# A change to a kernel

A Trainium2 kernel in raw Bass. Each change is traced through the code before it is run; then its result is given, and at the end why.

## The inputs

From the reference program:

~~~python
D_MODEL = 2048
BATCH = 1
SEQ = 256
DEPTH = 1
M_HEADS = 4
M_HEAD_DIM = 256
M_WIDTH = M_HEADS * M_HEAD_DIM
M_CHUNK = 64
M_CONV = 4
A_HEADS = 8
A_HEAD_DIM = 128
A_WIDTH = A_HEADS * A_HEAD_DIM
MOBA_BLOCK = 256
MOBA_TOPK = 3
Q_CHUNK = 16
REL_BUCKETS = 32
REL_MAX_DIST = 128
N_GROUPS = 4
EXP_PER_GROUP = 8
N_EXPERTS = N_GROUPS * EXP_PER_GROUP
TOP_K_IN_GROUP = 2
D_FF_EXPERT = 256
N_BRANCH = 2
RMS_EPS = 1e-6
LN_EPS = 1e-5
IN_COLS = 4 * M_WIDTH + 2 * M_HEADS + 3 * A_WIDTH + N_BRANCH * D_MODEL
kernel_name = 'hybrid_mlstm_moba_hmoe'
_drawn_inputs = setup_inputs
def setup_inputs(seed: int = 0) -> dict:
    key = jax.random.key(seed)
    ks = jax.random.split(key, 20)
    f32 = jnp.float32
    def nrm(k, shape, scale):
        return jax.random.normal(k, shape, f32) * scale
    i_bias = nrm(ks[4], (DEPTH, M_HEADS), 0.1)
    f_bias = jnp.linspace(3.0, 6.0, M_HEADS, dtype=f32)[None, :] + nrm(ks[5], (DEPTH, M_HEADS), 0.1)
    return {
        'x': nrm(ks[0], (BATCH, SEQ, D_MODEL), 1.0),
        'norm1_g': 1.0 + nrm(ks[1], (DEPTH, D_MODEL), 0.02),
        'w_in': nrm(ks[2], (DEPTH, D_MODEL, IN_COLS), D_MODEL ** -0.5),
        'conv_w': nrm(ks[3], (DEPTH, M_CONV, 2 * M_WIDTH), M_CONV ** -0.5),
        'if_bias': jnp.concatenate([i_bias, f_bias], axis=-1),
        'mnorm_g': 1.0 + nrm(ks[6], (DEPTH, M_WIDTH), 0.02),
        'w_branch_m': nrm(ks[7], (DEPTH, M_WIDTH, D_MODEL), M_WIDTH ** -0.5),
        'w_branch_a': nrm(ks[8], (DEPTH, A_WIDTH, D_MODEL), A_WIDTH ** -0.5),
        'w_out': nrm(ks[9], (DEPTH, D_MODEL, D_MODEL), D_MODEL ** -0.5),
        'rel_bias': nrm(ks[10], (REL_BUCKETS, A_HEADS), 0.5),
        'norm2_g': 1.0 + nrm(ks[11], (DEPTH, D_MODEL), 0.02),
        'w_grp': nrm(ks[12], (DEPTH, D_MODEL, N_GROUPS), D_MODEL ** -0.5),
        'b_grp': nrm(ks[13], (DEPTH, N_GROUPS), 0.01),
        'w_exp': nrm(ks[14], (DEPTH, D_MODEL, N_EXPERTS), D_MODEL ** -0.5),
        'b_exp': nrm(ks[15], (DEPTH, N_EXPERTS), 0.01),
        'w1': nrm(ks[16], (DEPTH, N_EXPERTS, D_MODEL, D_FF_EXPERT), D_MODEL ** -0.5),
        'w3': nrm(ks[17], (DEPTH, N_EXPERTS, D_MODEL, D_FF_EXPERT), D_MODEL ** -0.5),
        'w2': nrm(ks[18], (DEPTH, N_EXPERTS, D_FF_EXPERT, D_MODEL), D_FF_EXPERT ** -0.5),
        'final_g': 1.0 + nrm(ks[19], (D_MODEL,), 0.02),
    }
def setup_inputs(seed=0):
    import zlib
    import numpy as np
    out = dict(_drawn_inputs(seed))
    spreads = {}
    factors = {'mnorm_g': 3.285, 'b_grp': 4.928, 'b_exp': 11.581, 'final_g': 8.509, 'norm2_g': 2.76}
    for name, (base, spread) in spreads.items():
        noise = np.random.default_rng([zlib.crc32(name.encode()), seed]).standard_normal(out[name].shape)
        drawn = base * np.exp(spread * noise) if base else spread * noise
        out[name] = __import__('jax').numpy.asarray(drawn.astype(out[name].dtype))
    for name, factor in factors.items():
        out[name] = (out[name] * factor).astype(out[name].dtype)
    return out
~~~

## The kernel

This version passes the check below. Parts that the changes do not touch are left out, as marked.

~~~python
from contextlib import ExitStack, contextmanager
import numpy as np
import concourse.bass as bass
from concourse import mybir
F32 = mybir.dt.float32
F32R = mybir.dt.float32r
I32 = mybir.dt.int32
ALU = mybir.AluOpType
ACT = mybir.ActivationFunctionType
AX = mybir.AxisListType
ds = bass.ds
P = 128
T = 256
TT = T // P
D = 2048
DC = D // P
M_HEADS, M_DIM = 4, 256
# ... lines 18 to 22 left out
GROUPS, PER_GROUP = 4, 8
EXPERTS = GROUPS * PER_GROUP
# ... lines 25 to 27 left out
MASKED = -1e30
# ... lines 29 to 33 left out
UNIT = 256
# ... lines 35 to 47 left out
UNITS_OUT = D // UNIT
# ... lines 49 to 54 left out
UNITS = UNIT_OUT + UNITS_OUT
# ... lines 56 to 60 left out
N_PAIRS = EXPERTS // 2
# ... lines 62 to 74 left out
def first_unit(i, u):
    return isinstance(i, int) and i == 0 and u == 0
def last_unit(i, u):
    return isinstance(i, int) and i > 0 and u == 1
class Steps:
    def __init__(self, eng, sem):
        self.eng, self.sem, self.n, self.loops = eng, sem, 0, []
    def done(self, ins):
        ins.then_inc(self.sem, 1)
        self.n += 1
        value = self.n
        for i, per in self.loops:
            value = i * per + value
        self.eng.wait_ge(self.sem, value)
    @contextmanager
    def loop(self, start, end, per):
        entered = self.n
        with self.eng.Fori(start, end) as i:
# ... lines 93 to 97 left out
        self.n = entered + (end - start) * per
def layer(nc, x, norm1_g, w_in, conv_w, if_bias, mnorm_g, w_branch_m, w_branch_a, w_out, rel_bias,
          norm2_g, w_grp, b_grp, w_exp, b_exp, w1, w3, w2, final_g, onehot, out):
    ctx = ExitStack()
    with ctx:
        place = {"at": 2048, "end": 229 * 1000}
        def sb(name, shape, dt=F32, at=None):
# ... lines 105 to 108 left out
            assert where + size <= place["end"], (name, where + size)
            return nc.alloc_sbuf_tensor_at(name, shape, dt, offset=where)
        def sem(name):
            return ctx.enter_context(nc.semaphore(name))
        KB = 1024
# ... lines 114 to 132 left out
        AT_W2 = (place["end"] - 16 * KB) // 32 * 32
# ... lines 134 to 140 left out
        ident = sb("ident", [P, P])
        ones = sb("ones", [P, P])
        upto = sb("upto", [P, P])
        before = sb("before", [P, P])
# ... lines 145 to 148 left out
        stat = sb("stat", [P, 64])
# ... lines 150 to 165 left out
        AT_CONV = place["at"]
# ... lines 167 to 188 left out
        x2u = sb("x2u", [P, 2, TT, UNIT], at=AT_CONV + 12 * KB)
        x2T = sb("x2T", [P, 2, 2, T], at=AT_CONV + 16 * KB)
# ... lines 191 to 194 left out
        fold_r = sb("fold_r", [P, GROUPS + EXPERTS], at=AT_CONV + 6400)
        lgT = sb("lgT", [P, T], at=AT_CONV + 6656)
        place["at"] = AT_PHASE + 2 * KB + 256
        brt = sb("brt", [P, GROUPS + EXPERTS])
        sq2 = sb("sq2", [P, TT, UNITS_OUT])
        lr = sb("lr", [P, TT, GROUPS + EXPERTS])
        iota_e = sb("iota_e", [P, EXPERTS])
# ... lines 202 to 205 left out
        rt = sb("rt", [P, 5, TT, EXPERTS])
        sc = sb("sc", [P, 12, TT])
        table = sb("table", [P, 2, EXPERTS])
        oh = sb("oh", [P, TT, 2, EXPERTS])
        mk = sb("mk", [P, TT, EXPERTS], F32R)
        wt = sb("wt", [P, TT, EXPERTS])
        rank = sb("rank", [P, TT, EXPERTS])
# ... lines 213 to 215 left out
        pos = sb("pos", [P, TT, EXPERTS])
        starts = sb("starts", [P, EXPERTS, CHUNKS])
        starts_i = sb("starts_i", [1, EXPERTS, CHUNKS], I32)
# ... lines 219 to 221 left out
        rms_diag = sb("rms_diag", [P, TT, P])
# ... lines 223 to 240 left out
        ps = ctx.enter_context(nc.psum_tensor("ps", [P, 8, 512], F32))
        rev_dram = nc.dram_tensor("rev_dram", (A_HEADS, REV), F32, kind="Internal").ap()
        x_loaded = [sem("x_loaded_0"), sem("x_loaded_1")]
        par_loaded, late_loaded = sem("par_loaded"), sem("late_params_loaded")
        ident_ready, consts = sem("ident_ready"), sem("consts_ready")
        raw_loaded = [sem(f"raw_loaded{i}") for i in range(RAW)]
        rounded, split, used, acc_free = sem("rounded"), sem("split"), sem("used"), sem("acc_free")
        dve_s, pool_s = sem("dve_step"), sem("pool_step")
        squares, normed, turned, hi_ready, bank_free, first_rounded = (sem(n) for n in (
            "squares", "normed", "turned", "hi_ready", "bank_free", "first_weights_half_rounded"))
        param_turned, param_ready, wif_hi, wif_ready = (sem(n) for n in (
            "param_turned", "param_ready", "wif_hi", "wif_ready"))
        rev_summed, rev_ready, rev_stored, flip_loaded = (sem(n) for n in (
            "rev_summed", "rev_ready", "rev_stored", "bias_loaded"))
        conv_ready, conv_sig, first_tap, silu_done = (sem(n) for n in (
            "conv_ready", "conv_sigmoid", "first_tap", "silu_done"))
        if_products, if_copied, if_summed, absf_ready, expf_ready, onef_ready, lnf_ready, ls_ready, cum_summed, aa_ready = (
 sem(n) for n in ("if_products", "if_copied", "if_summed", "absf_ready", "expf_ready", "onef_ready", "lnf_ready",
                             "ls_ready", "cum_summed", "aa_ready"))
        aa_turned, aaT_ready, aa_spread, negM_ready, negM_turned, negMT_ready, mt_ready, expm_ready = (
            sem(n) for n in ("aa_turned", "aaT_ready", "aa_spread", "negM_ready", "negM_turned",
                             "negMT_ready", "mt_ready", "expm_ready"))
        o_ready, staged = sem("o_sigmoid_ready"), sem("staged")
        logits, scores, decay_arg, decay_exp = (sem(n) for n in (
            "logits_summed", "scores_summed", "decay_arg", "decay_exp"))
        negmax, prob_exp, prob_ready, scored_ready = (sem(n) for n in (
            "negmax_ready", "prob_exp", "prob_ready", "scored_ready"))
        prob_turned, num_summed, probT_ready, hm_ready, ha_summed, hm_turned, br_hi, br_lo = (
            sem(n) for n in ("prob_turned", "num_summed", "probT_ready", "hm_ready", "ha_summed",
                             "hm_turned", "branch_hi", "branch_lo"))
        root_go, root_done, gate_sig, y_sum, y_hi, y_ready = (sem(n) for n in (
            "root_go", "root_done", "gate_sigmoid", "y_sum", "y_hi", "y_ready"))
        x2_loaded, x2_ready, moe_par, iotas = (sem(n) for n in (
            "x2_loaded", "x2_ready", "expert_params_loaded", "iotas_ready"))
        squares2, x2_turned, x2T_ready, routed, wrt_ready = (sem(n) for n in (
            "squares2", "x2_turned", "x2T_ready", "router_summed", "router_weights_ready"))
        x2hi_ready, x2lo_ready = sem("x2hi_ready"), sem("x2lo_ready")
        lg_summed, lg_ready = sem("logits_by_expert_summed"), sem("logits_by_expert_copied")
        gexp_go, gexp_done, mk_ready, rank_summed, sel_ready, xg_summed, xg_act, xg_dve, tab_ready = (
            sem(n) for n in ("group_exp_go", "group_exp_done", "chosen_ready", "rank_summed",
                             "selection_ready", "gathered", "gathered_even", "gathered_odd",
                             "table_ready"))
        w13_loaded = [[sem(f"{w}_loaded_{h}") for h in ("first", "second")] for w in ("w1", "w3")]
        w2_loaded = [sem(f"w2_loaded{slot}") for slot in range(2)]
        w2_last = [sem(f"w2_last_piece{n}_loaded") for n in range(4)]
        w2_fourteenth = [sem(f"w2_pair14_piece{n}_loaded") for n in range(4)]
        xe_ready, h_parts, sg_ready, hid_ready, hid_turned, hidT_ready, y_summed, ys_ready = (
# ... lines 288 to 293 stand in the diff
        mix_ready, mix_turned, slots_ready, scattered, added, ys_rounded = (sem(n) for n in (
            "mix_ready", "mix_turned", "slots_ready", "scattered", "added", "ye_rounded"))
        fing_loaded, squares3, squares_total, out_stored, x2g_ready = (sem(n) for n in (
            "final_g_loaded", "squares3", "squares_total", "out_stored", "x2g_ready"))
        out_left = [sem("out_left_0"), sem("out_left_1")]
        out_right = [sem("out_right_0"), sem("out_right_1")]
        dve_x = sem("dve_expert_step")
        win_v = w_in.rearrange("(h k p) n -> p h k n", h=2, p=P)
        wout_v = w_out.rearrange("(h k p) n -> p h k n", h=2, p=P)
        wbm_v = w_branch_m.rearrange("(k p) n -> p k n", p=P)
        wba_v = w_branch_a.rearrange("(k p) n -> p k n", p=P)
        x_v = x.rearrange("(t p) d -> p t d", p=P)
        out_v = out.rearrange("(t p) d -> p t d", p=P)
        w1_v = w1.rearrange("e (p c) f -> p e c f", c=DC)
        w3_v = w3.rearrange("e (p c) f -> p e c f", c=DC)
        w2_v = w2.rearrange("e (p j) n -> p e j n", p=P)
        def group_place(g):
            return g % 4 // 2, g // 4 * 2 + g % 2
        def halves_sum(bank):
            return bank.rearrange("p (a n) -> p n a", a=2)
        tail_groups = [(0, 0), (1, 0), (0, 1), (1, 1), (0, 2), (1, 2), (0, 3), (1, 3)]
        tail_banks = (6, 7, 0, 1)
        LAST_COLUMNS = 5
        DVE_SQUARES = (0, 7)
        LAST = N_PAIRS - 1
        def gather_bank(c):
            return (c + 2) % 8 if c < 14 else c - 12
        def by_most(eng, experts):
            eng.wait_ge(tab_ready, 1)
# ... lines 323 to 329 left out
        def passes(eng, chunks, steps=None, per=0):
# ... lines 331 to 340 left out
        def _(sp):
# ... lines 342 to 379 left out
            with sp.Fori(1, UNITS_OUT // 2) as i:
# ... lines 381 to 386 left out
            def load_steps(b, e, w, first, end, loaded):
                sp.dma_start(w13[b][:, w, first:end], (w1_v, w3_v)[w][:, e, first:end]).then_inc(loaded, 16)
# ... lines 389 to 402 left out
            sp.wait_ge(x2lo_ready, UNITS_OUT)
# ... lines 404 to 468 left out
            def load_final_g(chunks):
                sp.wait_ge(xe_ready, EXPERTS * chunks)
# ... lines 471 to 473 left out
            for t, first, end, ready, count in ((1, 0, 1, out_left[1], 1), (1, 1, 2, out_left[1], 2), (0, 0, 2, out_left[0], 1),
                                                (1, 2, 4, out_right[1], 2), (0, 2, 4, out_right[0], 2)):
                cols = slice(first * quarter, end * quarter)
# ... lines 477 to 480 left out
        def _(pool):
# ... lines 482 to 485 left out
            steps.done(pool.memset(ident[:], 0.0))
            pool.affine_select(out=ident[:], in_=ident[:], compare_op=ALU.not_equal, fill=1.0, base=0,
# ... lines 488 to 498 left out
            choose(mask_ts, ALU.is_ge, MASKED, 0, [[-1, P]], 1)
            choose(mask_st, ALU.is_ge, MASKED, 0, [[1, P]], -1)
            choose(pick, ALU.not_equal, 1.0, 0, [[-1, M_HEADS], [0, P]], 1).then_inc(consts, 1)
            def root(col, n, turn):
                pool.wait_ge(root_go, turn)
                pool.tensor_tensor(stat[:, col:col + n], stat[:, col:col + n], power[:, 0:n], ALU.pow).then_inc(root_done, 1)
# ... lines 505 to 521 left out
            pool.wait_ge(x2_ready, UNITS_OUT + 1)
            pool.iota(iota_e[:], pattern=[[1, EXPERTS]], base=-SLOTS, channel_multiplier=0,
# ... lines 524 to 537 left out
        def _(act):
# ... lines 539 to 542 left out
            for t in range(TT):
                act.wait_ge(x_loaded[t], 16)
                act.activation(xsq[:, t, 0:D // 2], xin[:, t, 0:D // 2], ACT.Square,
                               accum_out=stat[:, t:t + 1]).then_inc(squares, 1)
            def round_half(q, turn, half):
# ... lines 548 to 550 left out
                act.activation(wsplit[:, q % 2, :, 0], wraw[:, q % RAW], ACT.Copy).then_inc(rounded, 1)
# ... lines 552 to 555 left out
            for g in range(DC // 2):
                if g == 0:
                    act.wait_ge(raw_loaded[0], 16)
                    act.activation(wsplit[:, 0, 0:HALF_K // 2, 0], wraw[:, 0, 0:HALF_K // 2], ACT.Copy).then_inc(first_rounded, 1)
                    act.activation(wsplit[:, 0, HALF_K // 2:, 0], wraw[:, 0, HALF_K // 2:], ACT.Copy).then_inc(rounded, 1)
# ... lines 561 to 564 left out
                for c in range(2):
                    act.activation(act_split[:, 2 * g + c, 0], ps[:, g, c * T:(c + 1) * T], ACT.Copy,
                                   scale=params[:, G1_ROW + 2 * g + c:G1_ROW + 2 * g + c + 1]).then_inc(hi_ready, 1)
# ... lines 568 to 573 left out
            def conv_pair(i):
                for u in range(2):
# ... lines 576 to 582 left out
                    for b in range(2):
                        last = act.activation(conv[:, u, b], pre[:, b, 0:T], ACT.Copy,
                                              scale=params[:, ds(i * 4 + (CONV_ROW + 2 * u + b), 1)])
# ... lines 586 to 589 left out
            act.activation(wif[:, :, 0], wif_raw[:], ACT.Copy).then_inc(wif_hi, 1)
# ... lines 591 to 597 left out
            act.activation(lsg[:], lsg[:], ACT.Exp, scale=-1.0).then_inc(expf_ready, 1)
# ... lines 599 to 610 left out
            act.activation(expm[:], expm[:], ACT.Exp, scale=-1.0).then_inc(expm_ready, 1)
            round_one(UNIT_VA, 5, UNITS_VA // 2 - 1)
            with act.Fori(0, M_HEADS) as i:
# ... lines 614 to 620 left out
                for a in range(2):
                    act.wait_ge(negmax, i * 2 + (a + 1))
                    act.activation(prob[:, a, 0:P], prob[:, a, 0:P], ACT.Exp,
                                   bias=stat[:, 8 + 2 * a:9 + 2 * a], accum_out=stat[:, 12 + 2 * a:13 + 2 * a])
                    act.activation(prob[:, a, P:REV], prob[:, a, P:REV], ACT.Exp,
                                   bias=stat[:, 9 + 2 * a:10 + 2 * a],
                                   accum_out=stat[:, 13 + 2 * a:14 + 2 * a]).then_inc(prob_exp, 1)
                for q in range(4, 8):
                    ahead(q)
                for a in range(2):
                    act.wait_ge(ha_summed, i * 2 + (a + 2))
                    act.activation(br_split[:, ds(i * 2 + (8 + a), 1), 0], ps[:, 4 + a, 0:T], ACT.Copy).then_inc(br_hi, 1)
                act.wait_ge(hm_turned, i + 2)
                for c in range(2):
                    act.activation(br_split[:, ds(i * 2 + c, 1), 0], ps[:, 6, c * T:(c + 1) * T], ACT.Copy,
                                   scale=params[:, ds(i * 2 + (MN_ROW + c), 1)]).then_inc(br_hi, 1)
# ... lines 637 to 643 left out
            def y_round(n):
                act.wait_ge(y_sum, n + 2)
                act.activation(act_split[:, ds(n * 2, 2), 0], bsum[:, 0], ACT.Copy).then_inc(y_hi, 1)
            def branch_pair(i):
                for u in range(2):
                    round_one(UNIT_BRANCH, 2 * u + 3, i)
                    if not first_unit(i, u):
                        y_round(i * 2 + (u - 1))
                    round_one(UNIT_BRANCH, 2 * u + 4, i)
            branch_pair(0)
            with act.Fori(1, UNITS_BRANCH // 2) as i:
                branch_pair(i)
            y_round(UNITS_BRANCH - 1)
            act.dma_start(wrt[:, :, 0:GROUPS], w_grp.rearrange("(c p) n -> p c n", p=P)).then_inc(moe_par, 16)
            act.dma_start(wrt[:, :, GROUPS:GROUPS + EXPERTS], w_exp.rearrange("(c p) n -> p c n", p=P)).then_inc(moe_par, 16)
            act.dma_start(brt[:, 0:GROUPS], b_grp.partition_broadcast(P)).then_inc(moe_par, 16)
            act.dma_start(brt[:, GROUPS:], b_exp.partition_broadcast(P)).then_inc(moe_par, 16)
            def x2T_copy(u, n):
                act.wait_ge(x2_turned, n + 1)
                act.activation(x2T[:, u], ps[:, u], ACT.Copy).then_inc(x2T_ready, 1)
            def out_unit(i, u, end=False):
                n = i * 2 + u
                cols = ds(i * (2 * UNIT) + u * UNIT, UNIT)
                if not (end and u == 1):
                    round_one(UNIT_OUT, 2 * u + 3, i)
                if not first_unit(i, u):
                    x2T_copy(1 - u, n - 1)
                if not end:
# ... lines 672 to 678 stand in the diff
                if not first_unit(i, u):
                    act.wait_ge(squares2, n)
                for t in range(TT):
                    last = act.activation(sqs[:, t], x2u[:, u, t], ACT.Square, accum_out=sq2[:, t, ds(n, 1)])
                last.then_inc(squares2, 1)
            for u in range(2):
                out_unit(0, u)
            with act.Fori(1, UNITS_OUT // 2 - 1) as i:
                for u in range(2):
# ... lines 688 to 693 stand in the diff
                                      accum_out=sc[:, 2, t:t + 1])
            last.then_inc(gexp_done, 1)
            act.wait_ge(gexp_go, 2)
            act.activation(sc[:, 6], sc[:, 5], ACT.Exp).then_inc(gexp_done, 1)
            for c in range(0, DC, 2):
                act.wait_ge(xg_summed, c + 1)
                act.activation(xg[:, c, 0:PAIRS], ps[:, gather_bank(c)], ACT.Copy, scale=g2T[:, c:c + 1]).then_inc(xg_act, 1)
            def silu_and_turn(s):
                act.wait_ge(h_parts, s * PARTS + 3)
                act.wait_ge(slots_ready, s + 2)
                act.wait_ge(hid_ready, s + 1)
                act.activation(sg[:], ps[:, 0, 0:FF], ACT.Sigmoid, scale=slot_rms[:, 0:1]).then_inc(sg_ready, 1)
                act.wait_ge(hid_turned, s + 2)
                act.wait_ge(y_summed, s * 4 + 1)
                act.activation(hidT[:].rearrange("p f n -> p (f n)"), ps[:, 1, 0:FC * P], ACT.Copy).then_inc(hidT_ready, 1)
                act.wait_ge(scattered, s * GROUPS_OUT + 1)
            def ys_round(s, n, end):
                act.wait_ge(y_summed, s * 4 + (end + 1))
                act.activation(ys_hi[:, n * 512:end * 512], ps[:, 2 + n:2 + end].rearrange("p a n -> p (a n)"),
                               ACT.Copy).then_inc(ys_rounded, 1)
            def experts(chunks):
                act.activation(spare[:], ident[:, 0:1], ACT.Sigmoid)
                act.wait_ge(x2_whole, TT)
                with act.Fori(0, N_PAIRS if chunks > 1 else LAST) as i:
                    with passes(act, chunks) as c:
                        s = i * chunks + c
                        silu_and_turn(s)
                        ys_round(s, 0, 2)
# ... lines 722 to 740 left out
            act.wait_ge(root_done, M_HEADS + 4)
            act.wait_ge(x2g_ready, LAST_COLUMNS)
            act.wait_ge(squares3, GROUPS_OUT)
            def scaled(t, cols):
                return act.activation(fin[:, t, cols], x2g[:, t, cols], ACT.Copy, scale=stat[:, 42 + t:43 + t])
# ... lines 746 to 748 left out
        def _(pe):
            pe.wait_ge(ident_ready, 1)
            for n in range(WARM):
                pe.matmul(ps[:, 6, 0:P], ident[:], ident[:], start=True, stop=True)
# ... lines 753 to 762 left out
            pe.transpose(ps[:, 7, P:P + PARAM_ROWS], param_rows[:], ident[0:PARAM_ROWS, 0:PARAM_ROWS]).then_inc(param_turned, 1)
# ... lines 764 to 848 left out
            for t in range(TT):
                last = pe.transpose(ps[0:M_HEADS, 6, t * P:(t + 1) * P], aa[:, t], ident[:])
# ... lines 851 to 859 left out
            for t in range(TT):
                last = pe.transpose(ps[0:M_HEADS, 7, t * P:(t + 1) * P], negM[:, t], ident[:])
            last.then_inc(negM_turned, 1)
            with pe.Fori(0, M_HEADS) as i:
# ... lines 864 to 881 left out
                for a in range(2):
                    pe.wait_ge(prob_ready, i * 2 + (a + 1))
                    for c in range(3):
                        last = pe.transpose(ps[:, 4 + a, c * P:(c + 1) * P], prob[:, a, c * P:(c + 1) * P], ident[:])
# ... lines 886 to 897 left out
                    pe.matmul(ps[:, 4 + a, 0:T], v_h[:, 0], probT[:, a, 0:T], start=True, stop=False)
                    pe.matmul(ps[:, 4 + a, P:T], v_h[:, 1], probT[:, a, T:REV], start=False, stop=True).then_inc(ha_summed, 1)
                pe.wait_ge(hm_ready, i + 1)
                for c in range(2):
                    for t in range(TT):
                        last = pe.transpose(ps[:, 6, c * T + t * P:c * T + (t + 1) * P], hm[:, t, c * P:(c + 1) * P], ident[:])
                last.then_inc(hm_turned, 1)
                gate_half(6)
                gate_half(7)
            pe.wait_ge(br_lo, M_HEADS + 1)
            def branch_pair(i):
                for q in range(PAIR_HALVES):
                    pe.wait_ge(split, i * PAIR_HALVES + (2 * UNIT_BRANCH + q + 1))
                    if q % 2 == 0:
                        pe.wait_ge(acc_free, i * 2 + (UNIT_BRANCH + q // 2 - 1))
                    w = wsplit[:, q % 2]
                    for b in range(2):
                        bank = ps[:, 4 * (1 - q // 2) + 2 * (q % 2) + b]
                        for k in range(HALF_K):
                            a = br_split[:, (q % 2) * HALF_K + k]
                            hi, lo = (w[:, k, part, b * P:(b + 1) * P] for part in range(2))
                            if last_unit(i, q // 2):
                                pe.matmul(bank[:, 0:T], hi, a[:, 0], start=k == 0, stop=False)
                                pe.matmul(bank[:, 0:T], hi, a[:, 1], start=False, stop=False)
                            else:
                                pe.matmul(bank, hi, a, start=k == 0, stop=False)
                            last = pe.matmul(bank[:, 0:T], lo, a[:, 0], start=False, stop=k == HALF_K - 1)
                    last.then_inc(used, 1)
            with pe.Fori(0, UNITS_BRANCH // 2 - 1) as i:
# ... lines 927 to 942 stand in the diff
                return last
            def out_pair(i, end=False):
                for u in range(2):
                    kind = token_half_in_place if end and u == 1 else token_half
                    half(kind, 2 * u, i * PAIR_HALVES + (2 * UNIT_OUT + 2 * u), i * 2 + (UNIT_OUT + u), bank=4)
                    route(i - 1, u)
                    half(kind, 2 * u + 1, i * PAIR_HALVES + (2 * UNIT_OUT + 2 * u + 1), None, bank=4)
                    turn_x2(1 - u, i * 2 + (u - 1))
            pe.wait_ge(acc_free, UNIT_OUT - 1)
            pe.wait_ge(y_ready, UNITS_BRANCH // 2 + 1)
            for q in range(PAIR_HALVES):
                if q == 2:
                    pe.wait_ge(y_ready, UNITS_BRANCH + 1)
                u, rows_half = q % 2, q // 2
                pe.wait_ge(split, 2 * UNIT_OUT + q + 1)
                token_half([ps[:, 4 + 2 * u], ps[:, 5 + 2 * u]], q, rows_half == 0, rows_half == 1, rows_half)
            turn_x2(0, 0)
            pe.wait_ge(wrt_ready, 1)
            out_pair(1)
# ... lines 962 to 968 stand in the diff
            for t in range(TT):
                last = pe.matmul(ps[:, 3, t * 64:t * 64 + n_r], lgT[:, t * P:(t + 1) * P], fold_r[:], start=True, stop=True)
            last.then_inc(routed, 1)
            for n in range(WARM_ROUTE):
                pe.matmul(ps[:, 6, 0:P], ident[:], ident[:], start=True, stop=True)
            pe.wait_ge(mk_ready, 1)
            pe.matmul(ps[:, 1, 0:EXPERTS], before_r[:], mk[:, 0], start=True, stop=True)
            pe.matmul(ps[:, 1, EXPERTS:2 * EXPERTS], ones_r[:], mk[:, 0], start=True, stop=False)
            pe.matmul(ps[:, 1, EXPERTS:2 * EXPERTS], before_r[:], mk[:, 1], start=False, stop=True)
            for t in range(TT):
                last = pe.matmul(ps[:, 1, 2 * EXPERTS:3 * EXPERTS], ones_r[:], mk[:, t], start=t == 0, stop=t == TT - 1)
            last.then_inc(rank_summed, 1)
            pe.wait_ge(rms_diag_ready, 1)
            for t in range(TT):
                last = pe.matmul(ps[:, 0, t * P:(t + 1) * P], ones[:], rms_diag[:, t], start=True, stop=True)
            last.then_inc(rms_summed, 1)
            for n in range(WARM_SELECT):
                pe.matmul(ps[:, 6, 0:P], ident[:], ident[:], start=True, stop=True)
            pe.wait_ge(sel_ready, 1)
            pe.wait_ge(x2lo_ready, UNITS_OUT)
            parts = [part[:].rearrange("p t (q c) -> p t c q", c=DC) for part in (x2hi, x2lo)]
            def gather(c, t):
                for k, part in enumerate(parts):
                    last = pe.matmul(ps[:, gather_bank(c)], part[:, t, c], sel[:, t], start=t == 0 and k == 0,
                                     stop=t == TT - 1 and k == 1)
                if t == TT - 1:
                    last.then_inc(xg_summed, 1)
            for t in range(TT):
                pe.wait_ge(sel_ready, t + 1)
                for c in range(8):
                    if t == 0 and c == 6:
                        pe.wait_ge(rank_read, 1)
# ... lines 1001 to 1005 left out
            def turn_mix(s):
# ... lines 1007 to 1009 left out
                for t in range(TT):
                    last = pe.transpose(ps[:, 1, (FC + t) * P:(FC + t + 1) * P], mix[:, t], ident[:])
                last.then_inc(mix_turned, 1)
            def hidden(i, s, operands, between=((), (), (), ())):
# ... lines 1014 to 1017 left out
                for part in range(PARTS):
# ... lines 1019 to 1023 left out
                    second_halves = {0: 32, LAST - 1: 96, LAST: 128}.get(i, 64) if isinstance(i, int) else 64
                    quarters = 32 if w == 0 and not (isinstance(i, int) and i == 0) else 0
                    pe.wait_ge(w13_loaded[w][h], second_halves if h else i * 32 + (32 + quarters))
                    for k in range(h * PART_K, (h + 1) * PART_K):
                        if isinstance(i, int) and i == LAST and w == 1 and k == DC * 3 // 4:
# ... lines 1029 to 1032 left out
                        if isinstance(i, int) and i == 0 and part == 0 and k == DC // 4 - 1:
# ... lines 1034 to 1039 left out
            def turn(s):
# ... lines 1041 to 1043 left out
                for f in range(FC):
                    last = pe.transpose(ps[:, 1, f * P:(f + 1) * P], hid[:, f * P:(f + 1) * P], ident[:])
                last.then_inc(hid_turned, 1)
            def rows(load_no, s, slot, ns=range(4), pieces=None):
                pe.wait_ge(hidT_ready, s + 2)
                pe.wait_ge(ys_ready, s * 2 + 1)
                if pieces is None:
                    pieces_more = 96 if slot == 0 and not (isinstance(load_no, int) and load_no == 0) else 0
# ... lines 1052 to 1124 left out
        def _(dve):
# ... lines 1126 to 1136 left out
            def rms(col, out_col, n, turn):
                dve.tensor_scalar(stat[:, out_col:out_col + n], stat[:, col:col + n], 1.0 / D, RMS_EPS,
                                  ALU.mult, ALU.add).then_inc(root_go, 1)
                dve.wait_ge(root_done, turn)
            dve.memset(rev[:, 0:P], MASKED)
            dve.memset(pre[:, :, 0:CONV - 1], 0.0)
            def right_squares(t):
                dve.wait_ge(x_loaded[t], 16)
                steps.done(dve.scalar_tensor_tensor(xsq[:, t, D // 2:], xin[:, t, D // 2:], 1.0, xin[:, t, D // 2:],
                                                    ALU.mult, ALU.mult, accum_out=stat[:, 4 + t:5 + t]))
                dve.wait_ge(squares, t + 1)
                dve.scalar_tensor_tensor(stat[:, 2 + t:3 + t], stat[:, t:t + 1], D * RMS_EPS, stat[:, 4 + t:5 + t],
                                         ALU.add, ALU.add).then_inc(root_go, 1)
            def norm(t):
                dve.wait_ge(root_done, t + 1)
                dve.wait_ge(ident_ready, 1)
                dve.tensor_scalar(diag[:, t], ident[:], stat[:, 2 + t:3 + t], float(D) ** 0.5, ALU.mult,
                                  ALU.mult).then_inc(normed, 1)
            def first_split(first, end):
                return dve.tensor_tensor(wsplit[:, 0, first:end, 1], wraw[:, 0, first:end],
                                         wsplit[:, 0, first:end, 0].bitcast(F32), ALU.subtract)
# ... lines 1158 to 1221 left out
            dve.tensor_tensor(fold[:], ident[0:4 * M_HEADS, 0:2 * M_HEADS], ident[0:4 * M_HEADS, 2 * M_HEADS:4 * M_HEADS],
# ... lines 1223 to 1226 left out
            steps.done(dve.tensor_tensor(ifg[:], ps[:, 5, 0:TT * 2 * M_HEADS].rearrange("p (t n) -> p t n", t=TT),
                                         ifb[:].unsqueeze(1).to_broadcast([P, TT, 2 * M_HEADS]), ALU.add))
# ... lines 1229 to 1257 left out
            mask_2 = mask_ts[:].unsqueeze(1).to_broadcast([P, 2, P])
            for n in range(2):
# ... lines 1260 to 1265 left out
                steps.done(dve.tensor_reduce(stat[:, 50:52], rows[:, :, 0:P], AX.X, ALU.max))
                steps.done(dve.tensor_tensor(negM[:, 1, 2 * n:2 * n + 2], negM[:, 1, 2 * n:2 * n + 2], stat[:, 50:52], ALU.max))
# ... lines 1268 to 1276 left out
            with steps.loop(0, M_HEADS, 11) as i:
# ... lines 1278 to 1289 left out
                for a in range(2):
# ... lines 1291 to 1295 left out
                    dve.tensor_reduce(stat[:, 8 + 2 * a:9 + 2 * a], prob[:, a, 0:P], AX.X, ALU.max, negate=True)
                    dve.tensor_reduce(stat[:, 9 + 2 * a:10 + 2 * a], prob[:, a, P:REV], AX.X, ALU.max,
# ... lines 1298 to 1304 left out
                steps.done(dve.reciprocal(stat[:, 16:20], stat[:, 12:16]))
                for a in range(2):
                    dve.tensor_scalar(prob[:, a, 0:P], prob[:, a, 0:P], stat[:, 16 + 2 * a:17 + 2 * a], None, ALU.mult)
                    dve.tensor_scalar(prob[:, a, P:REV], prob[:, a, P:REV], stat[:, 17 + 2 * a:18 + 2 * a], None,
# ... lines 1309 to 1316 left out
                for t in range(TT):
                    last = dve.tensor_scalar(stat[:, 32 + t:33 + t], ps[:, 6 + t, M_DIM:M_DIM + 1], -1.0,
                                             expm[:, t, ds(i, 1)], ALU.mult, ALU.max)
                steps.done(last)
                for t in range(TT):
                    last = dve.tensor_tensor(stat[:, 32 + t:33 + t], stat[:, 32 + t:33 + t],
                                             ps[:, 6 + t, M_DIM:M_DIM + 1], ALU.max)
                steps.done(last)
                steps.done(dve.reciprocal(stat[:, 34:36], stat[:, 32:34]))
                for t in range(TT):
                    last = dve.tensor_scalar(hm[:, t], ps[:, 6 + t, 0:M_DIM], stat[:, 34 + t:35 + t], None, ALU.mult)
# ... lines 1328 to 1332 left out
                dve.tensor_tensor(stat[:, 52:54], bn[:, :, 1], bn[:, :, 4], ALU.subtract)
# ... lines 1334 to 1336 left out
                steps.done(dve.tensor_tensor(stat[:, 52:54], stat[:, 52:54], stat[:, 52:54], ALU.mult))
                dve.scalar_tensor_tensor(stat[:, 36:38], stat[:, 52:54], 0.25, mean_var[:, :, 1], ALU.mult,
                                         ALU.add).then_inc(root_go, 1)
                dve.wait_ge(root_done, i + 3)
                for t in range(TT):
                    last = dve.tensor_scalar(hm[:, t], hm[:, t], mean_var[:, t, 0:1], stat[:, 36 + t:37 + t],
# ... lines 1343 to 1396 left out
            n_r = GROUPS + EXPERTS
            def router_weights():
                dve.memset(wrt[:, :, n_r:], 0.0)
                dve.wait_ge(moe_par, 16 * 4)
                dve.tensor_tensor(wrt[:, :, 0:n_r], wrt[:, :, 0:n_r], params[:, G2_ROW:].unsqueeze(2).to_broadcast([P, DC, n_r]),
                                  ALU.mult).then_inc(wrt_ready, 1)
                dve.wait_ge(y_ready, UNITS_BRANCH + 1)
                dve.tensor_tensor(fold_r[:], ident[:, 0:n_r], ident[:, 64:64 + n_r], ALU.add)
# ... lines 1405 to 1407 left out
            def out_sums(i, u, then_split=None):
                n = i * 2 + u
                if isinstance(i, int) and i == 0:
# ... lines 1411 to 1418 left out
                if not (isinstance(i, int) and i == 0):
                    dve.wait_ge(x2T_ready, n - 1)
                dve.tensor_tensor(x2u[:, u], x2[:, :, ds(i * (2 * UNIT) + u * UNIT, UNIT)], osum[:],
                                  ALU.add).then_inc(x2_ready, 1)
            def x2_split(n, u, start):
                dve.wait_ge(x2hi_ready, n + 1)
                cols = ds(start, UNIT)
                dve.tensor_tensor(x2lo[:, :, cols], x2u[:, u], x2hi[:, :, cols].bitcast(F32),
                                  ALU.subtract).then_inc(x2lo_ready, 1)
            def out_pair(i):
                for u in range(2):
                    if isinstance(i, int):
                        split_one(UNIT_OUT, 2 * u + 3, i)
                        if u == 0:
                            router_weights()
                        split_one(UNIT_OUT, 2 * u + 4, i)
                        out_sums(i, u)
                    else:
                        out_sums(i, u, 2 * u + 3)
                        split_one(UNIT_OUT, 2 * u + 4, i)
                    if not first_unit(i, u):
                        x2_split(i * 2 + (u - 1), 1 - u, i * (2 * UNIT) + (u - 1) * UNIT)
            out_pair(0)
            with dve.Fori(1, UNITS_OUT // 2 - 1) as i:
                out_pair(i)
            split_half(3, HALVES - 1)
            out_sums(UNITS_OUT // 2 - 1, 0)
            x2_split(UNITS_OUT - 3, 1, D - 3 * UNIT)
            dve.wait_ge(squares2, UNITS_OUT - 1)
            x2_split(UNITS_OUT - 2, 0, D - 2 * UNIT)
            dve.wait_ge(x2T_ready, UNITS_OUT - 2)
            dve.wait_ge(x2lo_ready, UNITS_OUT - 2)
            dve.wait_ge(used, HALVES)
            for t in range(TT):
                last = dve.tensor_tensor(x2u[:, 1, t], ps[:, 6 + t, 0:UNIT], x2[:, t, D - UNIT:], ALU.add)
            last.then_inc(x2_ready, 1)
            dve.wait_ge(x2_ready, UNITS_OUT + 1)
            for t in range(TT):
# ... lines 1457 to 1475 stand in the diff
            dve.wait_ge(iotas, 1)
            for t in range(TT):
                last = dve.scalar_tensor_tensor(lr[:, t], ps[:, 3, t * 64:t * 64 + n_r], stat[:, 22 + t:23 + t], brt[:],
                                                ALU.mult, ALU.add)
# ... lines 1480 to 1504 stand in the diff
            steps.done(dve.tensor_tensor_scan(table[:, 1, 1:], ones[:, 0:EXPERTS - 1], ps[:, 1, 2 * EXPERTS:3 * EXPERTS - 1],
                                              0.0, ALU.mult, ALU.add))
            steps.done(dve.tensor_tensor(pos[:], ranks, table[:, 1:2].to_broadcast([P, TT, EXPERTS]), ALU.add))
            for k in range(2):
                last = dve.tensor_tensor(rt[:, k], oh[:, :, k], pos[:], ALU.mult)
            steps.done(last)
            steps.done(dve.tensor_reduce(stat[:, 44:48], rt[:, 0:2].rearrange("p k t e -> p (k t) e"), AX.X, ALU.add))
            for t in range(TT):
                dve.tensor_scalar(sel[:, t], iota_s[:], stat[:, 44 + t:45 + t], None, ALU.is_equal).then_inc(sel_first, 1)
                if t == 1:
                    dve.tensor_copy(rank[:], ranks)
                    dve.tensor_copy(table[:, 0], ps[:, 1, 2 * EXPERTS:3 * EXPERTS])
                    dve.wait_ge(rms_summed, 1)
                    dve.tensor_copy(rms_row[:], ps[:, 0, 0:T]).then_inc(rank_read, 1)
                dve.wait_ge(sel_first, t + 1)
                dve.scalar_tensor_tensor(sel[:, t], iota_s[:], stat[:, 46 + t:47 + t], sel[:, t].bitcast(F32),
                                         ALU.is_equal, ALU.add).then_inc(sel_ready, 1)
            dve.wait_ge(gexp_done, 2)
            steps.done(dve.tensor_scalar(sc[:, W_1], sc[:, E_EXP], 1.0, None, ALU.add))
            steps.done(dve.tensor_tensor(sc[:, W_1], sc[:, W_1], sc[:, GSUM], ALU.mult))
            steps.done(dve.reciprocal(sc[:, W_1], sc[:, W_1]))
            steps.done(dve.tensor_tensor(sc[:, W_2], sc[:, W_1], sc[:, E_EXP], ALU.mult))
            steps.done(dve.tensor_tensor(wt[:], oh[:, :, 0], by_token(W_1, EXPERTS), ALU.mult))
            steps.done(dve.tensor_tensor(rt[:, 3], oh[:, :, 1], by_token(W_2, EXPERTS), ALU.mult))
            dve.tensor_tensor(wt[:], wt[:], rt[:, 3], ALU.add)
            dve.tensor_reduce(stat[:, 35:36], table[:, 0], AX.X, ALU.max)
            for c in range(CHUNKS):
                last = dve.tensor_scalar(starts[:, :, c], table[:, 1], float(c * SLOTS), float(PAIRS), ALU.add, ALU.min)
            steps.done(last)
            dve.tensor_copy(starts_i[:], starts[0:1])
            dve.tensor_copy(most_i[:], stat[0:1, 35:36]).then_inc(tab_ready, 1)
# ... lines 1536 to 1539 left out
            def gathered(first, end):
                for c in range(first, end, 2):
                    dve.wait_ge(xg_summed, c + 1)
                    dve.tensor_scalar(xg[:, c, 0:PAIRS], ps[:, gather_bank(c)], g2T[:, c:c + 1], None, ALU.mult).then_inc(xg_dve, 1)
                dve.wait_ge(xg_act, end // 2)
                dve.wait_ge(xg_dve, end // 2)
# ... lines 1546 to 1553 left out
            def make_mix(i, c, s):
                dve.wait_ge(mix_turned, s + 1)
                dve.wait_ge(iotas, 2)
                for b in range(2):
                    for t in range(TT):
                        last = dve.tensor_scalar(mix[:, t, b * SLOTS:(b + 1) * SLOTS],
                                                 iota_c[:, ds(c, 1)].rearrange("p c s -> p (c s)"),
                                                 rank[:, t, ds(i * 2 + b, 1)], wt[:, t, ds(i * 2 + b, 1)],
                                                 ALU.is_equal, ALU.mult)
# ... lines 1563 to 1583 left out
            def ys_split_part(rounded_at, n, end):
                dve.wait_ge(ys_rounded, rounded_at)
                dve.tensor_tensor(ys_lo[n // 2][:, n % 2 * 512:(n % 2 + end - n) * 512],
                                  ps[:, 2 + n:2 + end].rearrange("p a n -> p (a n)"),
                                  ys_hi[:, n * 512:end * 512].bitcast(F32), ALU.subtract).then_inc(ys_ready, 1)
# ... lines 1589 to 1669 left out
            steps_f.done(dve.tensor_reduce(stat[:, 40:42], sq2[:, :, 0:4], AX.X, ALU.add))
# ... lines 1671 to 1673 left out
            for n in range(2):
                cols = slice(n * 512, (n + 1) * 512)
                dve.tensor_scalar(fin[:, 1, cols], x2g[:, 1, cols], stat[:, 43:44], None, ALU.mult).then_inc(out_left[1], 1)
            dve.wait_ge(x2_final, GROUPS_OUT)
            for t, n in ((1, 2), (1, 3), (0, 3)):
                cols = slice(n * 512, (n + 1) * 512)
                dve.scalar_tensor_tensor(fin[:, t, cols], x2[:, t, cols], stat[:, 42 + t:43 + t], fin_g[:, cols],
# ... lines 1681 to 1700 left out
~~~

## The check

Each version is built for the chip and then run in the instruction-level simulator with its race detector on. The run must end, and the outputs must be finite and agree with the reference within bounds. A version can fail by a data race, a semaphore race, a deadlock, NaN or inf, wrong values, a read of memory that it has not written, or a refusal by the build. The simulator fills memory that was never written with NaN and refuses most reads of bytes that still belong to an earlier tile. The race detector takes semaphore waits and drains, with what follows from them, as order. Queue order serves between TensorE's matmuls and transposes, except in the row-tile case below; on another engine it does not order a compute instruction's write after an earlier compute instruction's read, whatever the distance. It also counts as data races, when nothing orders them, two engines on one PSUM bank and 32-partition quadrant, reads included; two matmuls from different row tiles of one tiling mode into one bank and quadrant; and two Pool instructions in which different Q7 cores both read or both write the same 16 partitions, the cores being counted from each operand's start partition. A wait on an engine's compute instruction covers its earlier compute instructions. Most reads of SBUF or PSUM bytes last written under another tensor's name are refused, padding included.

## Change 1, to the kernel above

~~~diff
--- before.py
+++ after.py
@@ -288,6 +288,7 @@
             sem(n) for n in ("xe_ready", "hidden_parts", "hidden_sigmoid", "hid_ready", "hid_turned",
                              "hidT_ready", "ye_summed", "ye_ready"))
         first_quarter = sem("first_quarter_of_w1_used")
+        x2T_right = sem("last_x2T_right_copied")
         rms_diag_ready, rms_summed, rank_read, x2_whole, x2_final, sel_first, w3_last = (sem(n) for n in (
             "rms_diag_ready", "rms_row_summed", "ranks_and_rms_row_read", "x2_whole", "x2_final", "first_choice_marked",
             "w3_last_quarter_loaded"))
@@ -672,7 +673,8 @@
                     round_one(UNIT_OUT, 2 * u + 4, i)
                 act.wait_ge(x2_ready, n + 2)
                 if end and u == 1:
-                    x2T_copy(u, n)
+                    act.wait_ge(x2_turned, n + 1)
+                    act.activation(x2T[:, u, 0], ps[:, u, 0:T], ACT.Copy).then_inc(x2T_ready, 1)
                 act.activation(x2hi[:, :, cols], x2u[:, u], ACT.Copy).then_inc(x2hi_ready, 1)
                 if end and u == 1:
                     return
@@ -688,6 +690,10 @@
                     out_unit(i, u)
             out_unit(UNITS_OUT // 2 - 1, 0, end=True)
             out_unit(UNITS_OUT // 2 - 1, 1, end=True)
+            act.wait_ge(root_done, M_HEADS + 3)
+            for t in range(TT):
+                last = act.activation(rms_diag[:, t], ident[:], ACT.Copy, scale=stat[:, 22 + t:23 + t])
+            last.then_inc(rms_diag_ready, 1)
             act.wait_ge(gexp_go, 1)
             for t in range(TT):
                 last = act.activation(rt[:, 4, t, 0:GROUPS], lr[:, t, 0:GROUPS], ACT.Exp, bias=sc[:, 1, t:t + 1],
@@ -927,16 +933,18 @@
                 branch_pair(i)
             branch_pair(UNITS_BRANCH // 2 - 1)
             n_r = GROUPS + EXPERTS
-            def turn_x2(u, n):
+            def turn_x2(u, n, end=False):
                 pe.wait_ge(x2_ready, n + 2)
                 for c in range(2):
                     for t in range(TT):
-                        last = pe.transpose(ps[:, u, c * T + t * P:c * T + (t + 1) * P],
-                                            x2u[:, u, t, c * P:(c + 1) * P], ident[:])
+                        turned_to = ps[:, 3, t * P:(t + 1) * P] if end and c == 1 else ps[:, u, c * T + t * P:c * T + (t + 1) * P]
+                        last = pe.transpose(turned_to, x2u[:, u, t, c * P:(c + 1) * P], ident[:])
                 last.then_inc(x2_turned, 1)
             def route(i, u):
                 pe.wait_ge(x2T_ready, i * 2 + (u + 1))
                 for c in range(2):
+                    if c == 1 and u == 1 and isinstance(i, int) and i == UNITS_OUT // 2 - 1:
+                        pe.wait_ge(x2T_right, 1)
                     last = pe.matmul(ps[c * 64:(c + 1) * 64, 2, 0:T],
                                      wrt[:, ds(i * 4 + (2 * u + c), 1)].rearrange("p c n -> p (c n)"), x2T[:, u, c],
                                      start=first_unit(i, u), stop=i == UNITS_OUT // 2 - 1 and u == 1)
@@ -962,7 +970,7 @@
             with pe.Fori(2, UNITS_OUT // 2 - 1) as i:
                 out_pair(i)
             out_pair(UNITS_OUT // 2 - 1, end=True)
-            turn_x2(1, UNITS_OUT - 1)
+            turn_x2(1, UNITS_OUT - 1, end=True)
             route(UNITS_OUT // 2 - 1, 0)
             route(UNITS_OUT // 2 - 1, 1).then_inc(lg_summed, 1)
             pe.wait_ge(lg_ready, 1)
@@ -1457,19 +1465,20 @@
                 last = dve.scalar_tensor_tensor(sqs[:, t], x2u[:, 1, t], 1.0, x2u[:, 1, t], ALU.mult, ALU.mult,
                                                 accum_out=sq2[:, t, UNITS_OUT - 1:])
             steps.done(last)
+            dve.wait_ge(x2_turned, UNITS_OUT)
+            dve.tensor_copy(x2T[:, 1, 1], ps[:, 3, 0:T]).then_inc(x2T_right, 1)
             steps.done(dve.tensor_reduce(stat[:, 20:22], sq2[:], AX.X, ALU.add))
             rms(20, 22, TT, M_HEADS + 3)
             GMAX, GNEG, GSUM, EMAX, E2MAX, E_DIFF, E_EXP, FIRST, W_1, W_2 = range(10)
             def by_token(row, n):
                 return sc[:, row].unsqueeze(2).to_broadcast([P, TT, n])
-            def first_of(chosen, values, top, n):
-                iota_n = iota_e[:, 0:n].unsqueeze(1).to_broadcast([P, TT, n])
+            def first_of(values, top, n):
                 for t in range(TT):
                     last = dve.scalar_tensor_tensor(rt[:, 1, t, 0:n], values[:, t], sc[:, top, t:t + 1], iota_e[:, 0:n],
                                                     ALU.is_ge, ALU.mult)
                 steps.done(last)
                 steps.done(dve.tensor_reduce(sc[:, FIRST], rt[:, 1, :, 0:n], AX.X, ALU.min))
-                steps.done(dve.tensor_tensor(chosen, iota_n, by_token(FIRST, n), ALU.is_equal))
+            iota_32 = iota_e[:].unsqueeze(1).to_broadcast([P, TT, EXPERTS])
             dve.wait_ge(lg_summed, 1)
             dve.tensor_copy(lgT[:], ps[:, 2, 0:T]).then_inc(lg_ready, 1)
             dve.wait_ge(routed, 1)
@@ -1480,25 +1489,29 @@
             steps.done(last)
             g_log, e_log = lr[:, :, 0:GROUPS], lr[:, :, GROUPS:]
             steps.done(dve.tensor_reduce(sc[:, GMAX], g_log, AX.X, ALU.max))
-            first_of(rt[:, 2, :, 0:GROUPS], g_log, GMAX, GROUPS)
-            steps.done(dve.tensor_scalar(rt[:, 2, :, 0:GROUPS], rt[:, 2, :, 0:GROUPS], -MASKED, MASKED, ALU.mult, ALU.add))
+            first_of(g_log, GMAX, GROUPS)
+            for t in range(TT):
+                last = dve.tensor_scalar(rt[:, 2, t, 0:GROUPS], iota_e[:, 0:GROUPS], sc[:, FIRST, t:t + 1], MASKED,
+                                         ALU.not_equal, ALU.mult)
+            steps.done(last)
             for t in range(TT):
                 last = dve.tensor_tensor(rt[:, 0, t].rearrange("p (g e) -> p g e", g=GROUPS),
                                          e_log[:, t].rearrange("p (g e) -> p g e", g=GROUPS),
                                          rt[:, 2, t, 0:GROUPS].unsqueeze(2).to_broadcast([P, GROUPS, PER_GROUP]), ALU.add)
             steps.done(last)
             steps.done(dve.tensor_reduce(sc[:, EMAX], rt[:, 0], AX.X, ALU.max))
-            dve.tensor_scalar(sc[:, GNEG], sc[:, GMAX], -1.0, None, ALU.mult).then_inc(gexp_go, 1)
-            first_of(oh[:, :, 0], rt[:, 0], EMAX, EXPERTS)
+            first_of(rt[:, 0], EMAX, EXPERTS)
+            steps.done(dve.tensor_tensor(oh[:, :, 0], iota_32, by_token(FIRST, EXPERTS), ALU.is_equal))
             steps.done(dve.scalar_tensor_tensor(rt[:, 0], oh[:, :, 0], 2 * MASKED, rt[:, 0], ALU.mult, ALU.add))
             steps.done(dve.tensor_reduce(sc[:, E2MAX], rt[:, 0], AX.X, ALU.max))
+            first_of(rt[:, 0], E2MAX, EXPERTS)
+            for t in range(TT):
+                last = dve.scalar_tensor_tensor(mk[:, t], iota_e[:], sc[:, FIRST, t:t + 1], oh[:, t, 0], ALU.is_equal, ALU.add)
+            last.then_inc(mk_ready, 1)
+            dve.tensor_tensor(oh[:, :, 1], iota_32, by_token(FIRST, EXPERTS), ALU.is_equal)
+            dve.tensor_scalar(sc[:, GNEG], sc[:, GMAX], -1.0, None, ALU.mult).then_inc(gexp_go, 1)
             dve.tensor_tensor(sc[:, E_DIFF], sc[:, E2MAX], sc[:, EMAX], ALU.subtract).then_inc(gexp_go, 1)
-            first_of(oh[:, :, 1], rt[:, 0], E2MAX, EXPERTS)
-            dve.tensor_tensor(mk[:], oh[:, :, 0], oh[:, :, 1], ALU.add).then_inc(mk_ready, 1)
             x2_split(UNITS_OUT - 1, 1, D - UNIT)
-            for t in range(TT):
-                last = dve.tensor_scalar(rms_diag[:, t], ident[:], stat[:, 22 + t:23 + t], None, ALU.mult)
-            last.then_inc(rms_diag_ready, 1)
             dve.memset(table[:, 1, 0:1], 0.0)
             dve.wait_ge(rank_summed, 1)
             ranks = ps[:, 1, 0:2 * EXPERTS].rearrange("p (t e) -> p t e", t=TT)
~~~

### Trace

1. The hunks, in order.
- Hunk 1: new semaphore `x2T_right`.
- Hunk 2 (ScalarE, last unit n = 7, u = 1): copies only `ps[:, 1, 0:T]` into `x2T[:, 1, 0]`; one `x2T_ready` increment as before.
- Hunk 3 (ScalarE): `rms_diag` is now written here from `ident` and `stat[:, 22:24]`, behind `root_done >= 7`; increments `rms_diag_ready`.
- Hunk 4 (TensorE): with `end`, the c = 1 transposes go to `ps[:, 3, 0:256]`; `route(3, 1)` waits `x2T_right` before c = 1.
- Hunk 5: the last `turn_x2` gets `end=True`.
- Hunk 6 (VectorE): copies `ps[:, 3, 0:T]` into `x2T[:, 1, 1]` behind `x2_turned >= 8`; `first_of` loses its third step; new `iota_32`.
- Hunk 7 (VectorE): new group mask, `mk` built from `sc[:, FIRST]`, `oh[:, :, 1]` written without `steps.done`, both `gexp_go` increments moved down, the `rms_diag` block removed.

2. Counts. UNITS_OUT = 2048 / 256 = 8. `turn_x2` runs for n = 0, then in `out_pair(i)` for n = 2i − 1 and 2i (i = 1: 1, 2; i = 2: 3, 4; i = 3: 5, 6), then n = 7: 8 increments. VectorE waits 8 and ScalarE waits n + 1 = 8; both are met only by the last transpose. `x2T_ready` still ends at 8, which `route(3, 1)` needs (3·2 + 2). `x2T_right` is incremented once and waited at 1.

3. Is bank 3 free when the new transposes write it? The printed earlier TensorE use is `branch_pair`, bank 4·(1 − q//2) + 2·(q%2) + b = 3 for q = 3, b = 1. Its readers on VectorE are left out. TensorE passes `y_ready >= UNITS_BRANCH + 1` in the first out pair, before any `turn_x2`, and `turn_x2` waits `x2_ready >= 9`, incremented by the `ps[:, 6 + t]` add on VectorE, which covers that engine's earlier instructions. The out phase passes `bank=4`; the bodies of `half` and `token_half_in_place` are left out. Nothing printed shows bank 3 in use.

4. Can two engines meet on a bank? The Trainium skill, "PSUM — Partial Sum Buffer", says any two engines on one bank and quadrant collide, reads included. After `x2_turned = 8` ScalarE reads bank 1, VectorE reads bank 3, and `route` writes bank 2: three banks. The next write of bank 3 is the `lgT` matmul behind `pe.wait_ge(lg_ready, 1)`; `lg_ready` comes from a VectorE copy issued after the new one, and TensorE has also waited `x2T_right`. Bank 1 is next written after `mk_ready`, TensorE having passed `x2T_ready >= 8`. The same page says a starting matmul clears written-bits, not data; transposes overwrite and nothing accumulates in bank 3, and the open group in bank 2 is untouched.

5. Does the VectorE write of `x2T[:, 1, 1]` overtake an earlier access? Slot 1 last held unit 5. ScalarE wrote it in `x2T_copy(1, 5)` (`x2T_ready` = 6); `route(2, 1)`, inside `out_pair(3)`, waited 2·2 + 2 = 6 and read it. Those matmuls precede the n = 7 transposes on TensorE, and the wait `x2_turned >= 8` on that engine's instruction covers its earlier ones. VectorE also holds `dve.wait_ge(x2T_ready, UNITS_OUT - 2)`. ScalarE writes the disjoint half `x2T[:, 1, 0]`. Both halves are written under the name `x2T` before `route(3, 1)` reads them: c = 0 behind `x2T_ready >= 8`, c = 1 behind `x2T_right`. Shapes are [128, 256] fp32 on both sides.

6. A cycle? `turn_x2(1, 7)` needs `x2_ready >= 9`, given before the VectorE wait on `x2_turned`. The copy then frees TensorE, which gives `lg_summed`. ScalarE's `root_done >= 7` needs `root_go` from `rms(20, 22, ...)`, whose reduce needs `squares2 >= 7`, which ScalarE gave in unit 6. `x2_split(7)` needs `x2hi_ready >= 8`, issued before the new ScalarE wait. `rms_summed` depends on `rms_diag_ready`, which depends on nothing later than the Pool root. No wait closes on itself.

7. `rms_diag` on ScalarE. `stat[:, 22:24]` is written by `rms`, then by Pool's `root`, which increments `root_done`; ScalarE uses the same value, M_HEADS + 3, that VectorE waits in `rms`. No printed later write touches columns 22 and 23. A Copy with a [128, 1] scale appears as a per-partition pointer operand in the Trainium skill, "ScalarE: Activation LUTs"; the product ident·rms is unchanged. Could older bytes under `rms_diag` (placed from `AT_PHASE`) still be in use? Most of the overlapping names are left out. The write follows `root_done >= 7`, hence `root_go`, hence all VectorE work up to `rms`, itself after `used >= HALVES` and `x2_turned >= 8`; the old position added only routing steps and the last `x2_split`, none on the bytes of `rms_diag`. The removed block carried no wait.

8. Group mask. Old: (1 if chosen)·1e30 − 1e30, giving 0 or −1e30. New: (iota ≠ FIRST)·(−1e30), giving −0 or −1e30; the sum with `e_log` is equal. `sc[:, FIRST]` is read after the reduce's `steps.done`, and this step has its own `steps.done` before the next `first_of` rewrites it.

9. `mk` = (iota == FIRST) + `oh[:, t, 0]`, the old sum, still written as F32R from a VectorE instruction with all inputs starting at partition 0. `sc[:, FIRST]` and `oh[:, :, 0]` are both behind `steps.done`. `sc` row 7 is not rewritten in the printed lines afterwards: W_1, W_2 are rows 8, 9.

10. Is `oh[:, :, 1]` read without order? Previously `steps.done` followed its write. The Trainium skill, "VectorE: DVE Perf Modes", warns that a same-engine read after write needs a semaphore. The first reader is `rt[:, k] = oh[:, :, k] * pos`, k = 1. Between them stand `steps.done(dve.tensor_tensor_scan(...))` and `steps.done(pos)`; each waits on a later VectorE instruction, which covers the earlier write. It writes other bytes than `oh[:, t, 0]`, which the `mk` step reads.

11. `gexp_go`. Two increments, both VectorE, GNEG first, then E_DIFF. ScalarE's wait at 1 guards `sc[:, 1]`, the wait at 2 guards `sc[:, 5]`. Can different increments meet the wait at 1? Both come from one engine queue, and the check takes a wait on an engine's instruction as covering its earlier ones, so either count implies GNEG is written. GMAX, EMAX and E2MAX are behind `steps.done`. ScalarE's `rt[:, 4]` and `sc[:, 2]` are read by VectorE only after `gexp_done >= 2`, or not at all in the printed lines.

12. Step counts on `dve_s` fall by two (group mask merged, last `oh` step dropped); `Steps.n` counts in Python outside any printed loop, so values follow.

13. Weighing. No fault was found. The riskiest new accesses are the VectorE read of bank 3, closed by `dve.wait_ge(x2_turned, UNITS_OUT)` and `pe.wait_ge(lg_ready, 1)`, and the unsignalled `oh[:, :, 1]` write, closed by the scan's `steps.done`. Residual doubt lies in the unprinted owners of bank 3 and of the bytes under `rms_diag`. The version is expected to pass.

Verdict before the run: it passes the check (chance of passing: 82 in 100).

### Result

The version passed the check.

## Why change 1 passed

A near version failed with a data race:

~~~text
PsumBankConflict: PSUM bank conflict (core 0): DVE READ(ps) and the earlier Activation READ(ps) both use PSUM bank 1, partitions 0-31, and nothing orders them: the earlier instruction is Activation instruction #257 and engine DVE is only synchronized with Activation instructions through #255.
Prior Instruction I-1694 : ACT Activation wait:S[x2_turned]>=8 out=[dt.float32@x2T_116_set+512:[[1024, 128], [1, 256]]] in=[dt.float32@ps_set+512:[[4096, 128], [1, 256]], 0, 1, 0] func=ActivationFunctionType.Copy  update:S[x2T_ready]++1
[cut]
~~~

From that version to this one (the hunks that bear on the fault; one other is left out):

~~~diff
--- before.py
+++ after.py
@@ -691,6 +691,4 @@
             out_unit(UNITS_OUT // 2 - 1, 0, end=True)
             out_unit(UNITS_OUT // 2 - 1, 1, end=True)
-            act.wait_ge(lg_summed, 1)
-            act.activation(lgT[:, P:T], ps[:, 2, P:T], ACT.Copy).then_inc(lg_right, 1)
             act.wait_ge(root_done, M_HEADS + 3)
             for t in range(TT):
@@ -936,10 +934,10 @@
             branch_pair(UNITS_BRANCH // 2 - 1)
             n_r = GROUPS + EXPERTS
-            def turn_x2(u, n):
+            def turn_x2(u, n, end=False):
                 pe.wait_ge(x2_ready, n + 2)
                 for c in range(2):
                     for t in range(TT):
-                        last = pe.transpose(ps[:, u, c * T + t * P:c * T + (t + 1) * P],
-                                            x2u[:, u, t, c * P:(c + 1) * P], ident[:])
+                        turned_to = ps[:, 3, t * P:(t + 1) * P] if end and c == 1 else ps[:, u, c * T + t * P:c * T + (t + 1) * P]
+                        last = pe.transpose(turned_to, x2u[:, u, t, c * P:(c + 1) * P], ident[:])
                 last.then_inc(x2_turned, 1)
             def route(i, u):
@@ -973,9 +971,9 @@
                 out_pair(i)
             out_pair(UNITS_OUT // 2 - 1, end=True)
-            turn_x2(1, UNITS_OUT - 1)
+            turn_x2(1, UNITS_OUT - 1, end=True)
             route(UNITS_OUT // 2 - 1, 0)
             route(UNITS_OUT // 2 - 1, 1).then_inc(lg_summed, 1)
-            for t in range(TT):
-                pe.wait_ge((lg_ready, lg_right)[t], 1)
+            pe.wait_ge(lg_ready, 1)
+            for t in range(TT):
                 last = pe.matmul(ps[:, 3, t * 64:t * 64 + n_r], lgT[:, t * P:(t + 1) * P], fold_r[:], start=True, stop=True)
             last.then_inc(routed, 1)
@@ -1469,5 +1467,5 @@
             steps.done(last)
             dve.wait_ge(x2_turned, UNITS_OUT)
-            dve.tensor_copy(x2T[:, 1, 1], ps[:, 1, T:2 * T]).then_inc(x2T_right, 1)
+            dve.tensor_copy(x2T[:, 1, 1], ps[:, 3, 0:T]).then_inc(x2T_right, 1)
             steps.done(dve.tensor_reduce(stat[:, 20:22], sq2[:], AX.X, ALU.add))
             rms(20, 22, TT, M_HEADS + 3)
@@ -1483,5 +1481,5 @@
             iota_32 = iota_e[:].unsqueeze(1).to_broadcast([P, TT, EXPERTS])
             dve.wait_ge(lg_summed, 1)
-            dve.tensor_copy(lgT[:, 0:P], ps[:, 2, 0:P]).then_inc(lg_ready, 1)
+            dve.tensor_copy(lgT[:], ps[:, 2, 0:T]).then_inc(lg_ready, 1)
             dve.wait_ge(routed, 1)
             dve.wait_ge(iotas, 1)
~~~

The change splits the evacuation of the last transposed unit between ScalarE and VectorE. Both copies wait on `x2_turned >= 8`, and nothing orders one against the other. They must therefore read different banks.

The near version left all four transposes in `ps[:, 1]`. ScalarE read `ps[:, 1, 0:T]`, which is I-1694 in the message (offset 512 is bank 1, 256 columns, `wait:S[x2_turned]>=8`). VectorE read `ps[:, 1, T:2 * T]`, likely the DVE read that the message does not print. The columns are disjoint, but the message counts a conflict per bank and quadrant. The Trainium skill, "PSUM — Partial Sum Buffer", agrees: a ScalarE read against a VectorE read collides on trn2 even at disjoint columns, and the readers mostly get wrong data.

In the kernel before the change ScalarE alone read this unit from bank 1, through `x2T_copy`. In this version `turned_to = ps[:, 3, t * P:(t + 1) * P] if end and c == 1` and `dve.tensor_copy(x2T[:, 1, 1], ps[:, 3, 0:T])` put VectorE's half in bank 3. The next write of bank 3 stands behind `pe.wait_ge(lg_ready, 1)`.

The near version also split `lgT` over bank 2 between the two engines, both behind `lg_summed` only. The same conflict is likely there (not run). This version has one VectorE copy of `ps[:, 2, 0:T]`.

The trace in hindsight. Step 4 decided it: ScalarE on bank 1, VectorE on bank 3, `route` on bank 2.

Step 10 holds: the first printed reader of `oh[:, :, 1]` is `rt[:, k] = oh[:, :, k] * pos`, k = 1, behind two `steps.done`. The recount of steps 2, 5 and 12 stands (8 turns, `x2T_ready` 6 and 8, two steps fewer).

Steps 3 and 7 rested on left-out lines: the readers of bank 3, `half`, and most of the names under `rms_diag`. The simulator pass settles both doubts for the checker only.

To carry over. When a PSUM evacuation is split between ScalarE and VectorE behind one producer semaphore, check that the two parts lie in different banks or quadrants, because disjoint columns of one bank still collide. Then check the previous reader and the next writer of the bank newly taken.
